# A change to a kernel

A Trainium2 kernel in raw Bass. Each change is traced through the code before it is run; then its result is given, and at the end why.

## The inputs

From the reference program:

~~~python
D_MODEL = 1024
BATCH = 1
SEQ = 1024
DEPTH = 1
D_MIX = D_MODEL
D_SGU = D_MIX // 2
SGU_GROUPS = 4
SGU_GROUP_DIM = D_SGU // SGU_GROUPS
CHUNK = 128
N_HEADS = 8
HEAD_DIM = (D_MIX - D_SGU) // N_HEADS
N_KV_HEADS = 2
GQA_GROUP = N_HEADS // N_KV_HEADS
ROT_DIM = HEAD_DIM // 4
ROPE_THETA = 500000.0
IDX_HEADS = 8
IDX_DIM = 64
TOPK_MAX = 256
Q_BLOCK = 128
D_FF = 4 * D_MODEL
EPS = 1e-6
COL_SIZES = (D_SGU, D_SGU,
             N_HEADS * HEAD_DIM,
             N_KV_HEADS * HEAD_DIM,
             N_KV_HEADS * HEAD_DIM,
             IDX_HEADS * IDX_DIM,
             IDX_DIM,
             IDX_HEADS)
D_IN = sum(COL_SIZES)
_first_inputs = first_inputs
_narrow_inputs = first_inputs
RWKV_WIDTH = D_MODEL // 2
RWKV_HEAD = 64
RWKV_HEADS = RWKV_WIDTH // RWKV_HEAD
DECAY_LORA = 64
AAA_LORA = 64
GATE_LORA = 128
LNX_EPS = 64e-5
DECAY_SCALE = math.exp(-0.5)
SSM_WIDTH = D_MODEL // 2
SSM_GROUP = 16
SSM_GROUPS = SSM_WIDTH // SSM_GROUP
SSM_STATE = 64
def setup_inputs(seed=0):
    out = dict(first_inputs(seed))
    for name, value in second_inputs(seed + 1).items():
        if name != "x":
            out[name + "_2"] = value
    return out
def setup_inputs(seed=0):
    import zlib
    import numpy as np
    out = dict(_drawn_inputs(seed))
    spreads = {}
    factors = {}
    for name, (base, spread) in spreads.items():
        noise = np.random.default_rng([zlib.crc32(name.encode()), seed]).standard_normal(out[name].shape)
        drawn = base * np.exp(spread * noise) if base else spread * noise
        out[name] = __import__('jax').numpy.asarray(drawn.astype(out[name].dtype))
    for name, factor in factors.items():
        out[name] = (out[name] * factor).astype(out[name].dtype)
    return out
~~~

## The kernel

This version passes the check below. Parts that the changes do not touch are left out, as marked.

~~~python
from contextlib import ExitStack, nullcontext
import numpy as np
import concourse.bass as bass
from concourse import mybir
P = 128
S = 1024
D = 1024
HALF = 512
KT = D // P
NT = S // P
D_SGU = 512
HEADS = 8
HD = 64
# ... lines 14 to 19 left out
SHIFT_TILES = 14
GATE_TILES = 16
SSM_TILES = 16
# ... lines 23 to 37 left out
COLS = [
# ... lines 39 to 44 left out
COL_AT = {}
# ... lines 46 to 61 left out
        self.sem = nc.alloc_semaphore(name) if ctx is None else ctx.enter_context(nc.semaphore(name))
# ... lines 63 to 66 left out
    def __init__(self, of, base, every=1):
        self.sem, self.of, self.base, self.every = of.sem, of, base, every
    def at(self, count):
        return self.of.n + self.base + self.every * count
class Core:
    def __init__(self, nc, ctx, dram):
        self.nc, self.ctx, self.dram = nc, ctx, dram
        self.names, self.shared, self.passing = {}, {}, None
        self.ring_order, self.ring_turn = [], 0
        self.psum = ctx.enter_context(nc.psum_tensor("psum", [P, 8, HALF], F32))
        self.ring = self.sbuf(ctx, "weight_ring", [P, RING, KT * P])
        self.cols = self.sbuf(ctx, "cols", [P, N_COLS])
# ... lines 79 to 89 left out
        self.acc_free = self.flag("acc_free")
        self.posted = self.flag("posted")
# ... lines 92 to 101 left out
        self.pe_done = self.flag("pe_done")
        self.load_done = self.flag("load_done")
# ... lines 104 to 114 left out
    def pair(self, ctx, name, shape):
# ... lines 116 to 133 left out
        at = COL_AT[name][0] + t
        return self.cols[:, at:at + n]
    def const(self, name):
        at, n = CONST_AT[name]
        return self.consts[:, at:at + n]
class Chain:
    def __init__(self, eng, of):
        self.eng, self.of, self.n = eng, of, of.n
# ... lines 142 to 151 left out
    sem, value = chain
# ... lines 153 to 161 left out
def prefetch(sp, K, after, used0, total):
    if after is None:
        return
    weights, cols = after
# ... lines 166 to 169 left out
def rms_norm(nc, K, ctx, src, tiles, out, gain, bias=None, add=None, size=None, eps="eps",
             side=None, store=None):
    size = size or tiles * P
    with ExitStack() as ctx:
        sq = K.sbuf(ctx, "squares", [P, 2, S])
        odd = K.sbuf(ctx, "odd_squares", [P, S])
# ... lines 176 to 180 left out
        with nc.Block(no_gpsimd_drain=True) as block:
            if side or store is not None:
                @block.sync
                def _(sp):
                    if side:
                        sp.dma_start(side[0], side[1]).then_inc(K.load_done.sem, 16)
# ... lines 187 to 277 left out
def opening(nc, K, x, of, cos, sin, room, w_val):
    LATER = 2 * KT
    FIRST_BY_PE, ALTERNATE = KT + 1, 3
    psum = K.psum
    with ExitStack() as ctx:
# ... lines 283 to 285 left out
        part, row, sq = room[:, 0, :], room[0:1, 1, :], room[:, 2:4, :]
# ... lines 287 to 297 left out
        _, after = K.turn_of_ring()
        by_pe = [s for s in range(FIRST_BY_PE, LATER) if (s - FIRST_BY_PE) % 2 == 0 or s > FIRST_BY_PE + 2 * (ALTERNATE - 1)]
        by_dve = [s for s in range(LATER) if s not in by_pe]
        at = {}
# ... lines 302 to 308 left out
        with nc.Block(no_gpsimd_drain=True) as block:
            @block.sync
            def _(sp):
                sp.dma_start(K.cols[:], K.dram["cols"]).then_inc(K.setup.sem, 16)
                sp.dma_start(K.consts[:], K.dram["consts"]).then_inc(K.setup.sem, 16)
                sp.dma_start(pos_i[:], K.dram["positions"].broadcast_to([P, S])).then_inc(K.load_done.sem, 16)
# ... lines 315 to 317 left out
                for s in range(LATER):
                    if s >= RING:
                        wait_emptied(sp, s - RING)
                    sp.dma_start(K.ring[:, s % RING, :], K.dram["w_ada"][s]).then_inc(K.slab_loaded[s % RING].sem, 16)
                sp.dma_start(w_val, K.dram["w_val"]).then_inc(w_val_landed.sem, 16)
                weights, cols = after
                for slot in range(RING):
                    wait_emptied(sp, LATER - RING + slot)
                    sp.dma_start(K.ring[:, slot, 0:cols], weights[slot]).then_inc(K.slab_loaded[slot].sem, 16)
            @block.tensor
            def _(pe):
                def add_to_row(standing, moving, first, last):
                    for h in range(2):
                        mm = pe.matmul(psum[0:1, 2 + h, :], standing, moving[:, h * HALF:(h + 1) * HALF], start=first,
                                       stop=last)
                        if last:
                            mm.then_inc(K.pe_done.sem, 1)
# ... lines 335 to 355 left out
                mm.then_inc(K.pe_done.sem, 1)
# ... lines 357 to 365 left out
                mm.then_inc(K.pe_done.sem, 1)
                K.stay_busy(pe, 0, 14)
            @block.vector
            def _(dve):
# ... lines 370 to 390 left out
                dve.tensor_copy(rows_again.rearrange("p (a i) -> p a i", i=16),
                                K.const("ident")[0:16, 0:16].unsqueeze(1).broadcast_to([16, 8, 16])).then_inc(rows_ready, 1)
# ... lines 393 to 407 left out
                dve.wait_ge(K.pe_done.sem, pe0 + 1)
                c.step(dve.tensor_tensor(out=K.mod[:, 0:KT], in0=psum[:, 6, 0:KT], in1=K.col("b_ada", 0, KT), op=ALU.add))
                dve.wait_ge(K.pe_done.sem, pe0 + 4)
# ... lines 411 to 419 left out
            def _(act):
# ... lines 421 to 423 left out
                act.sem_inc(K.acc_free.sem, 2)
                act.sem_inc(K.posted.sem, 2)
# ... lines 426 to 443 left out
                for h in range(2):
                    act.wait_ge(K.pe_done.sem, pe0 + 2 + h)
                    act.activation(row[:, h * HALF:(h + 1) * HALF], psum[0:1, 2 + h, :], ACT.Copy).then_inc(row_kept.sem, 1)
# ... lines 447 to 456 left out
SIGNED = 2
# ... lines 458 to 466 left out
TURN = 16
# ... lines 468 to 473 left out
def rotate_and_score(nc, K, x, parts, rot, cos, sin, packed, partner, score, val, w_idx, w_val, bits):
    N = 10
    weights = [K.dram["w_rot"][t] for t in ROT_ORDER]
    high, low = parts
    psum = K.psum
    used0, loaded0 = K.slab_used.n + RING, [f.n for f in K.slab_loaded]
    ahead, after = K.turn_of_ring()
# ... lines 481 to 485 left out
    with ExitStack() as ctx:
# ... lines 487 to 514 left out
        with nc.Block(no_gpsimd_drain=True) as block:
            @block.sync
            def _(sp):
# ... lines 518 to 520 left out
                def load_mod(q):
                    if q < FIRST_BY_RING:
                        if q >= 4:
                            sp.wait_ge(mod_added.sem, mod_added.n + q - 3)
                        sp.dma_start(slots[q % 4], K.dram["w_ada"][2 * KT + q]).then_inc(landed[q % 4].sem, 16)
# ... lines 526 to 531 left out
                    sp.dma_start(K.ring[:, slot, :], K.dram["w_ada"][2 * KT + q]).then_inc(K.slab_loaded[slot].sem, 16)
# ... lines 533 to 547 left out
            def _(pe):
                def score_pair(p):
# ... lines 550 to 553 left out
                    for i in (2 * p, 2 * p + 1):
                        b, h = steps[i]
                        rows, n = slice((h % 2) * HD, (h % 2 + 1) * HD), (b + 1) * P
# ... lines 557 to 571 left out
                for t in range(N):
                    pe.wait_ge(K.slab_split.sem, split0 + t + 1)
                    if t >= 2:
                        pe.wait_ge(K.acc_free.sem, kept0 + t - 1)
# ... lines 576 to 591 left out
            def _(act):
# ... lines 593 to 609 left out
                for t in range(N):
# ... lines 611 to 616 left out
                    act.activation(rot[:, t, :], two(2 * (t % 2)), ACT.Copy).then_inc(K.acc_free.sem, 1)
# ... lines 618 to 620 left out
            def _(pool):
                def pack(t):
                    at = 2 * TURN * GROUPS[group_of[t]].index(t)
                    pool.wait_ge(K.acc_free.sem, kept0 + t + 1)
# ... lines 625 to 656 left out
            def _(dve):
# ... lines 658 to 661 left out
                def rotate(g):
                    tiles = GROUPS[g]
                    rows, other = slice(0, 2 * TURN * len(tiles)), partner
                    dve.wait_ge(rows_packed, 32 * (tiles[-1] + 1))
                    dve.stream_shuffle(other[rows], packed[rows, :], PARTNER).then_inc(swapped, 1)
                    dve.wait_ge(swapped, g + 1)
                    dve.tensor_tensor(out=packed[rows, :], in0=packed[rows, :], in1=cos[rows, :], op=ALU.mult).then_inc(times_cos, 1)
                    dve.tensor_tensor(out=other[rows], in0=other[rows], in1=sin[rows, :], op=ALU.mult).then_inc(times_sin, 1)
                    dve.wait_ge(times_cos, g + 1)
                    dve.wait_ge(times_sin, g + 1)
                    dve.tensor_tensor(out=packed[rows, :], in0=packed[rows, :], in1=other[rows], op=ALU.subtract).then_inc(rotated, 1)
# ... lines 673 to 742 left out
def select_and_gate(nc, K, parts, merged, score, bits, rot, found, cos, sin, packed):
# ... lines 744 to 752 left out
    ahead, after = K.turn_of_ring()
    assert ahead
    with ExitStack() as ctx:
# ... lines 756 to 767 left out
        most, side, grow = (K.sbuf(ctx, n, [P, SIGNED]) for n in ("most_less", "side", "to_next"))
# ... lines 769 to 791 left out
        with nc.Block(no_gpsimd_drain=True) as block:
            @block.sync
            def _(sp):
                sp.dma_start(w[:], K.dram["w_spatial"]).then_inc(K.load_done.sem, 16)
                sp.dma_start(bias[:], K.dram["b_spatial"].broadcast_to([P, 4, P])).then_inc(K.load_done.sem, 16)
# ... lines 797 to 815 left out
            def _(pe):
                def tokens(n, k, first, last):
                    slot, cols, at = k // 2, slice(k % 2 * D_SGU, (k % 2 + 1) * D_SGU), slice(n * P, (n + 1) * P)
# ... lines 819 to 834 left out
                def sum_mod():
# ... lines 836 to 839 left out
                    mm.then_inc(K.pe_done.sem, 1)
# ... lines 841 to 897 left out
            def _(act):
                def gelu_gate(t):
                    act.wait_ge(K.slab_used.sem, used0 + RING + RING + t + 1)
                    act.wait_ge(K.pe_done.sem, pe0 + 1)
# ... lines 902 to 953 left out
            def _(pool):
# ... lines 955 to 988 left out
                def rotate_last(part):
                    rows, other = packed[turned_rows, :], partner[turned_rows, :]
# ... lines 991 to 1032 left out
            def _(dve):
# ... lines 1034 to 1075 left out
                def add_mod_bias():
                    dve.wait_ge(K.pe_done.sem, pe0 + 1)
# ... lines 1078 to 1151 left out
def attend(nc, K, rot, val, never, found, out, gated):
# ... lines 1153 to 1170 left out
    with ExitStack() as ctx:
# ... lines 1172 to 1189 left out
        psum = K.psum
# ... lines 1191 to 1228 left out
        with nc.Block(no_gpsimd_drain=True) as block:
# ... lines 1230 to 1254 left out
            def _(pe):
                def logits(p):
                    pair = (2 * p, 2 * p + 1)
                    b = steps[2 * p][0]
                    n = (b + 1) * P
                    for lo in range(0, n, HALF):
                        w = min(HALF, n - lo)
                        for i in pair:
# ... lines 1263 to 1265 left out
                            rows = slice((u % 2) * HD, (u % 2 + 1) * HD)
# ... lines 1267 to 1468 left out
def mix_and_ffn(nc, K, x_twin, room_twin, hid_twin, weights, x_from, w_up, w_down, gain, bias, first, x_dram, kept, out=None, shared_block=None):
# ... lines 1470 to 1472 left out
    ahead, after = K.turn_of_ring()
# ... lines 1474 to 1476 left out
    psum = K.psum
# ... lines 1478 to 1481 left out
    def tiles(buf, i, n=1):
# ... lines 1483 to 1518 left out
    with ExitStack() as ctx:
# ... lines 1520 to 1647 left out
        with nc.Block(no_gpsimd_drain=True) if shared_block is None else nullcontext(shared_block) as block:
            @block.sync
            def _(sp):
# ... lines 1651 to 1778 left out
                for n in range(STEPS):
# ... lines 1780 to 1785 left out
                    if 50 <= n < 50 + RING and after is not None:
                        slab, cols = n - 50, after[1]
                        sp.dma_start(K.ring[:, slab, 0:cols], after[0][slab]).then_inc(K.slab_loaded[slab].sem, 16)
# ... lines 1789 to 1810 left out
            def _(pe):
# ... lines 1812 to 1893 left out
                def up(what, i):
                    side, slot, of, bank = {
# ... lines 1896 to 2751 left out
def shift_and_features(nc, K, h, parts, parts_dram, decay_dram, gate_dram, mag, s5_dram, w_ahead, block):
    dram = K.dram
    high, low = parts
    gate, bonus = h[:, 0:WT, :], h[:, WT:2 * WT, :]
    N = SHIFT_TILES + GATE_TILES
    psum = K.psum
    used0, loaded0 = K.slab_used.n + RING, [f.n for f in K.slab_loaded]
    high0, split0, tile0 = K.slab_high.n - 2, K.slab_split.n - 2, K.tile_split.n - 2 * KT
    free0, mixed0, load0 = K.acc_free.n + 2, K.posted.n + 2, K.load_done.n
    pe_sem, act_sem, dve_sem = K.pe_done.sem, K.act_done.sem, K.dve_done.sem
    pe0, act0, dve0 = K.pe_done.n, K.act_done.n, K.dve_done.n
    ahead, after = K.turn_of_ring()
    assert ahead
    PE_EVENTS = [("gate", j, g) for j in range(WT) for g in range(2)]
    ACT_EVENTS = ["gate_in", "decay_in"] + [("gate", j, g) for j in range(WT) for g in range(2)]
    DVE_EVENTS = ["one_less"]
    for j in range(WT):
        PE_EVENTS += [("rates", j, 0)] + ([("bonus", j - 1)] if j else []) + [("rates", j, 1), ("sums", j)]
# ... lines 2770 to 2778 left out
    PE_EVENTS.append(("bonus", WT - 1))
    ACT_EVENTS += ["dt", "sin", "cos", "half", "exp_small"]
    pe_at, act_at, dve_at = ({e: base + n + 1 for n, e in enumerate(events)}
                             for base, events in ((pe0, PE_EVENTS), (act0, ACT_EVENTS), (dve0, DVE_EVENTS)))
    EARLY, LATE = 6 * 16, 3 * 16
    with ExitStack() as ctx:
        def buf(name, shape):
            return K.sbuf(ctx, name, list(shape))
        w_high = K.sbuf(ctx, "weight_high", [P, 2, KT * P], F32R)
        w_low = K.sbuf(ctx, "weight_low", [P, 2, KT * P], F32R)
        zm = buf("z_mixed", (P, 7, S))
        up = buf("lora_up", (P, 2, W2))
        no_reset = buf("no_reset", (P, HALF))
        one_less = buf("one_less_mu", (P, SHIFT_TILES))
        end = buf("decay_end", (P, WT, S // CH))
        feature = buf("features", (P, 10, 2, HALF))
        kk, norm, k_mod, b, run, tmp, rate, a, e0, e1 = (feature[:, n] for n in range(10))
        M, B = SSM_TILES, BLOCK
        dt, are, small, em, theta, turns, cos, sin, half, t0, t1, nr, ar, ai, rden, cr, ci = (
# ... lines 2798 to 2805 stand in the diff
        flat = feature[:].rearrange("p a g f -> p (a g f)")
        win = flat[:, 0:2 * M * B * 16].rearrange("p (o s m c) -> p o s m c", o=2, s=M, m=B)
        table = flat[:, 0:2 * M * P].rearrange("p (o s f) -> p o s f", o=2, s=M)
        q = flat[:, 2 * M * P:2 * M * P + 2 * M * PW * 16].rearrange("p (o s m c) -> p o s m c", o=2, s=M, m=PW)
        rest = flat[:, 2 * M * P + 2 * M * PW * 16:]
        b1, b2, t16 = (rest[:, n * M * 16:(n + 1) * M * 16].rearrange("p (s c) -> p s c", s=M) for n in range(3))
        pw = rest[:, 3 * M * 16:3 * M * 16 + 2 * M * PW].rearrange("p (o s n) -> p o s n", o=2, s=M)
        power = rest[:, 3 * M * 16 + 2 * M * PW:3 * M * 16 + 2 * M * PW + 20 * M].rearrange("p (o m s) -> p o m s", o=2, m=10)
        spare = zm[:, 2:7, :].rearrange("p t s -> p (t s)")
        product = spare[:, 0:M * PW * 16].rearrange("p (s m c) -> p s m c", s=M, m=PW)
        turned_stage = spare[:, 3 * S:5 * S].rearrange("p (n f) -> p n f", n=4)
# ... lines 2817 to 2822 stand in the diff
        LOADS = 2 * 4 + 8
        def wide(x, n):
            return x.unsqueeze(2).broadcast_to([P, M, n])
        early = [K.shared_flag(f"landed_{g}") for g in range(2)]
# ... lines 2827 to 2830 left out
        def of_heads(odd):
            return slice(odd * HD, (odd + 1) * HD)
        def sums_of(g, odd):
            return psum[of_heads(odd ^ g), 6 + odd, :]
# ... lines 2835 to 2839 left out
        def at(g):
            return slice(g * HALF, (g + 1) * HALF)
# ... lines 2842 to 2850 left out
        def wait_mixed(eng, n):
            eng.wait_ge(K.posted.sem, mixed0 + n + 1)
# ... lines 2853 to 2855 left out
        with nullcontext():
            @block.vector
            def _(dve):
# ... lines 2859 to 2867 left out
                def mix(n):
                    t, to = SHIFT_ORDER[n], zm[:, room_of(n), 1:S]
                    dve.wait_ge(K.acc_free.sem, free0 + n + 1)
                    dve.scalar_tensor_tensor(out=to, in0=banks(n).rearrange("p b f -> p (b f)")[:, 0:S - 1],
                                             scalar=K.col("mu", t), in1=to, op0=ALU.mult, op1=ALU.add) \
                        .then_inc(K.posted.sem, 1)
# ... lines 2874 to 2886 left out
                    done(("before", j, g), dve.tensor_tensor(out=tmp[:, g, :], in0=run[:, g, :], in1=rate[:, g, :],
                                                             op=ALU.subtract))
                def guard(j, g):
                    dve.wait_ge(pe_sem, pe_at["sums", j])
# ... lines 2891 to 2988 left out
                def inputs_scaled():
                    dve.wait_ge(K.load_done.sem, s5_load0 + 16 * LOADS)
# ... lines 2991 to 2994 left out
                def spread(x, n):
                    return x[:].unsqueeze(2).broadcast_to([P, M, n, 16])
                def powers(o, n):
                    return pw[:, o, :, 0:n].unsqueeze(3).broadcast_to([P, M, n, 16])
                def inputs_to_state(o):
# ... lines 3000 to 3004 left out
                    c.step(dve.tensor_tensor(out=win[:, o], in0=spread(x, B), in1=powers(0, B), op=ALU.mult))
                    c(dve.tensor_tensor(out=product[:, :, 0:B], in0=spread(y, B), in1=powers(1, B), op=ALU.mult))
                    c(dve.tensor_tensor(out=win[:, o], in0=win[:, o], in1=product[:, :, 0:B], op=op))
                    made["win", o] = c.n
                def state_to_outputs(o):
                    if o == 0:
                        c(dve.tensor_scalar(c_im[:], c_im[:], -1.0, None, op0=ALU.mult))
                    x, y, op = ((c_re, c_im, ALU.add), (c_im, c_re, ALU.subtract))[o]
                    c.step(dve.tensor_tensor(out=q[:, o], in0=spread(x, PW), in1=powers(0, PW), op=ALU.mult))
                    c(dve.tensor_tensor(out=product, in0=spread(y, PW), in1=powers(1, PW), op=ALU.mult))
# ... lines 3015 to 3025 stand in the diff
                    c(dve.tensor_copy(power[:, 1, 0, :], sin[:]))
                    for m in range(1, 10):
                        pc, ps = power[:, 0, m - 1, :], power[:, 1, m - 1, :]
# ... lines 3029 to 3033 left out
                def first_phases():
                    dve.wait_ge(win_turned.sem, win_turned.n + 2)
                    c(dve.memset(table[:, 0, :, 0:1], 1.0))
                    c(dve.memset(table[:, 1, :, 0:1], 0.0))
                def more_phases(m, parts_of=(0, 1)):
# ... lines 3039 to 3041 left out
                    part = product.rearrange("p s m c -> p (s m c)")[:, 0:M * n].rearrange("p (s n) -> p s n", n=n)
                    for o in parts_of:
                        x, y, op = ((er, ei, ALU.subtract), (ei, er, ALU.add))[o]
                        c(dve.tensor_tensor(out=table[:, o, :, n:2 * n], in0=x, in1=pc, op=ALU.mult))
                        c(dve.tensor_tensor(out=part, in0=y, in1=ps, op=ALU.mult))
# ... lines 3047 to 3056 stand in the diff
                for n in range(N):
                    if n + 2 < N:
                        split_w(n + 2)
# ... lines 3060 to 3063 left out
                    if n < SHIFT_TILES:
# ... lines 3065 to 3089 left out
                    if n in (23, 24):
                        state_to_outputs(n - 23)
                    if n == 25:
                        first_phases()
# ... lines 3094 to 3104 stand in the diff
            def _(sp):
                def load(n):
                    sp.wait_ge(K.slab_split.sem, split0 + n - RING + 1)
                    sp.dma_start(K.ring[:, n % RING, :],
                                 dram["w_shift"][SHIFT_ORDER[n]] if n < SHIFT_TILES else dram["w_gates"][n - SHIFT_TILES]) \
# ... lines 3110 to 3142 left out
                def load_state_space():
                    sp.wait_ge(act_sem, act_at["a", WT - 1, 1])
                    for to, name in ((b_re, "b_re"), (b_im, "b_im"), (c_re, "c_re"), (c_im, "c_im")):
                        for g in range(2):
                            rows = slice(g * HD, (g + 1) * HD)
                            sp.dma_start(to[rows], dram[name][rows, :, g * 16:(g + 1) * 16]).then_inc(K.load_done.sem, 16)
                    d_at = COL_AT["d_skip"][0]
# ... lines 3150 to 3156 stand in the diff
                    for half in range(2):
                        sp.dma_start(decay_dram[:, 2 * j + half, :], end[half * HD:(half + 1) * HD, j, :]) \
                            .then_inc(decay_stored.sem, 16)
                sp.dma_start(up[:], dram["lora_up"]).then_inc(K.load_done.sem, 16)
                sp.dma_start(no_reset[:], dram["r_consts"][:, R_AT["no_reset"][0]:R_AT["no_reset"][0] + HALF]) \
# ... lines 3162 to 3164 left out
                for n in range(N):
# ... lines 3166 to 3177 left out
                    if n >= SHIFT_TILES:
                        t = n - SHIFT_TILES
                        sp.wait_ge(K.acc_free.sem, free0 + n + 1)
                        sp.dma_start(gate_dram[t], stage(t)).then_inc(gates_stored[t % 2].sem, 16)
                    if n == 15:
                        load_state_space()
                    if n in (22, 23):
                        sp.wait_ge(stage_copied.sem, stage_copied.n + 4 * (n - 21))
                        sp.dma_start(win_dram[:, n - 22], turned_stage).then_inc(stage_stored.sem, 16)
# ... lines 3187 to 3200 stand in the diff
                    sp.wait_ge(late[g].sem, late0[g] + LATE * WT)
                    sp.wait_ge(gates_stored[g].sem, gates0[g] + 16 * (GATE_TILES // 2 - 1))
                sp.wait_ge(decay_stored.sem, decay_stored.n + 32 * WT)
            @block.tensor
            def _(pe):
                c = Chain(pe, K.pe_done)
                def product(n, inside=None):
                    pe.wait_ge(K.slab_split.sem, split0 + n + 1)
                    if n < SHIFT_TILES + 2:
                        wait_mixed(pe, n - 2)
                    else:
                        pe.wait_ge(K.acc_free.sem, free0 + n - 1)
                    for k in range(KT):
                        if k == KT // 2 and inside:
                            inside()
                        cols = slice(k * P, (k + 1) * P)
                        for m, (w, x) in enumerate(((w_high, high), (w_high, low), (w_low, high))):
                            for g in range(2):
                                mm = pe.matmul(banks(n)[:, g, :], w[:, n % 2, cols], x[:, k, at(g)],
                                               start=(k == 0 and m == 0), stop=(k == KT - 1 and m == 2))
                    mm.then_inc(K.slab_used.sem, 1)
                def part_of_half(n, g, k):
                    cols = slice(k * P, (k + 1) * P)
                    whi, wlo = w_ahead[n]
                    for m, (w, x) in enumerate(((whi, high), (whi, low), (wlo, high))):
                        mm = pe.matmul(banks(n)[:, g, :], w[:, cols], x[:, k, at(g)],
# ... lines 3227 to 3243 left out
                def rates(j, g):
                    cols = slice(j * P, (j + 1) * P)
                    if j or g:
                        pe.wait_ge(act_sem, act_at["a", j - (g == 0), 1 - g])
                    pe.matmul(psum[:, 4, :], up[0:64, 0, cols], zm[0:64, 0, at(g)], start=True, stop=True)
                    c.step(pe.matmul(psum[:, 5, :], up[64:128, 0, cols], zm[64:128, 0, at(g)], start=True, stop=True))
                def sums_by_quadrant(of):
                    for g in range(2):
                        for odd in range(2):
                            rows = of_heads(odd)
                            mm = pe.matmul(sums_of(g, odd), K.const("head_ones")[rows, rows], of[rows, g, :], start=True, stop=True)
# ... lines 3255 to 3263 left out
                def turn_win(o):
                    pe.wait_ge(dve_sem, made["win", o])
                    if o:
                        pe.wait_ge(stage_copied.sem, stage_copied.n + 4)
                    for s in range(M):
# ... lines 3269 to 3282 stand in the diff
                    column = (n - 4) // 3
                    if n >= 2:
# ... lines 3285 to 3292 stand in the diff
                    if n in (2, 3):
                        for j in (2 * n - 4, 2 * n - 3):
                            for g in range(2):
# ... lines 3296 to 3307 left out
            def _(act):
# ... lines 3309 to 3311 left out
                def keep(n):
                    wait_used(act, n)
                    if n < SHIFT_TILES:
# ... lines 3315 to 3320 left out
                        act.activation(zm[:, room_of(n), :], banks(n), ACT.Identity, scale=one_less[:, t:t + 1]) \
                            .then_inc(K.acc_free.sem, 1)
                    else:
                        t = n - SHIFT_TILES
# ... lines 3325 to 3330 left out
                        act.activation(stage(t), banks(n), ACT.Sigmoid).then_inc(K.acc_free.sem, 1)
# ... lines 3332 to 3347 left out
                    act.wait_ge(dve_sem, dve_at["before", j, g])
# ... lines 3349 to 3366 left out
                    for name, x in (("sin", sin), ("cos", cos), ("half", half)):
                        done(name, act.activation(x[:], x[:], ACT.Sin))
                    done("exp_small", act.activation(t0[:], small[:], ACT.Exp))
                def copy_stage(turn, ready, rows):
# ... lines 3371 to 3379 stand in the diff
                    if n == 16:
                        done("dt", act.activation(dt[:], K.col("log_dt", 0, M), ACT.Exp))
                        angles()
                    if n == 22:
# ... lines 3384 to 3392 stand in the diff
                    if n == 1:
                        wait_mixed(act, 1)
                        done("decay_in", act.activation(zm[0:64, 0, :], zm[0:64, 0, :], ACT.Tanh))
                    if n in (2, 3):
# ... lines 3397 to 3400 left out
                    if n >= 3 and j < WT:
# ... lines 3402 to 3405 left out
                            square(j, 0)
                            square(j, 1)
                            exps(j, 0)
                        if i == 2:
# ... lines 3410 to 3417 stand in the diff
        f.n += many
    for n in range(N):
        K.slab_loaded[n % RING].n += 16
def split_proj(dve, K, n, w_parts):
# ... lines 3422 to 3426 left out
def rwkv_chunks(nc, K, parts_dram, con, decay, y, bonus, gate, room, more_room, u_tokens, u_dram, block, w_parts):
    H, LEVELS = HEADS, 4
    TURNS = 4
    with ExitStack() as ctx:
        def buf(name, shape):
            return K.sbuf(ctx, name, list(shape))
# ... lines 3433 to 3455 left out
        low = buf("a_low", (P, H, CH))
# ... lines 3457 to 3474 left out
        psum = K.psum
# ... lines 3476 to 3487 left out
        def bank_heads(bank, n=HD):
# ... lines 3489 to 3496 left out
        def wait_u2(eng):
            eng.wait_ge(K.pe_done.sem, K.pe_done.n)
            eng.wait_ge(table_stored.sem, table_stored.n)
            eng.wait_ge(K.load_done.sem, K.load_done.n)
        with nullcontext():
            @block.sync
            def _(sp):
# ... lines 3504 to 3506 left out
                sp.wait_ge(K.pe_done.sem, K.pe_done.n)
# ... lines 3508 to 3518 left out
            def _(pe):
                def pair(n, rows, first, j, c):
# ... lines 3521 to 3525 left out
                def scores(n, jj):
# ... lines 3527 to 3542 left out
                    for jp in range(2):
                        j = 2 * jj + jp
                        for c in range(2):
                            for odd in range(2):
                                cols = slice(jp * 256 + c * P, jp * 256 + (c + 1) * P)
# ... lines 3548 to 3707 left out
                def variance(n):
                    pe.wait_ge(squared, n + 1)
                    pe.wait_ge(upper_x_made, min(n + 2, NT))
                    pe.matmul(psum[:, 3, :], K.const("head_ones"), sq[:], start=True, stop=True).then_inc(var_ready, 1)
# ... lines 3712 to 3875 left out
            def _(dve):
                wait_u2(dve)
                dve.memset(z[:, 0], 0.0).then_inc(z_made, 1)
                dve.scalar_tensor_tensor(out=centre[:], in0=K.const("head_ones"), scalar=-1.0 / HD,
                                         in1=K.const("ident"), op0=ALU.mult, op1=ALU.add).then_inc(centre_made, 1)
                def mask_scores(n, jj):
                    dve.wait_ge(abde_ready, 2 * n + jj + 1)
                    for odd in range(2):
                        bank = ((6, 7), (4, 5))[jj][odd]
                        dve.tensor_tensor(
# ... lines 3886 to 3889 left out
                            .broadcast_to([P, 2, 2, P]), op=ALU.mult).then_inc(abde_masked, 1)
# ... lines 3891 to 4024 left out
            def _(pool):
                ident = K.const("ident")
# ... lines 4027 to 4030 left out
                def eyes(n):
                    if n >= 2:
                        pool.wait_ge(x2_ready, 2 * (n - 1))
                    pool.tensor_copy(T[:, n % 2], eye[:].unsqueeze(1).broadcast_to([P, H, CH])).then_inc(eye_made, 1)
# ... lines 4035 to 4069 left out
BLOCK = 8
PW = BLOCK + 1
N_MASKS = (N_R - S) // P
def u2_tokens(nc, K, parts, room, con, decay, decay_dram, block):
    high, low = parts
    used0, loaded0 = K.slab_used.n, [f.n for f in K.slab_loaded]
    ahead, after = K.turn_of_ring()
    assert ahead and WT == RING
    with ExitStack() as ctx:
# ... lines 4079 to 4088 left out
        with nullcontext():
            @block.sync
            def _(sp):
# ... lines 4092 to 4095 left out
                for half, rows in enumerate((slice(0, HD), slice(HD, P))):
# ... lines 4097 to 4100 left out
                    sp.dma_start(decay[rows], chunk_decay[half]).then_inc(K.load_done.sem, 16)
# ... lines 4102 to 4122 left out
            def _(pe):
                for i, k in enumerate(reversed(range(KT))):
                    pe.wait_ge(K.slab_split.sem, split0 + i + 1)
                    at = slice(k * P, (k + 1) * P)
                    for m in range(BLOCK):
                        j = BLOCK - 1 - m
                        if i == 0 and m in (0, 2):
                            pe.wait_ge(K.acc_free.sem, K.acc_free.n + 1 + m // 2)
# ... lines 4131 to 4133 left out
                        if i == KT - 1:
                            mm.then_inc(K.pe_done.sem, 1)
# ... lines 4136 to 4138 left out
            def _(act):
                for m in range(BLOCK):
                    act.wait_ge(K.pe_done.sem, ready0 + m + 1)
# ... lines 4142 to 4153 left out
def rwkv_output(nc, K, out, y, parts, w_parts, g_a, gate_dram, s5, s5_dram, u_dram, last_tile, block):
    N, B = KT, BLOCK
    _, table, q, win_t, toeplitz = s5
    win_dram, table_dram, q_dram, lag_dram = s5_dram
    weights = K.dram["w_rwkv_proj"]
    psum = K.psum
# ... lines 4160 to 4162 left out
    ahead, after = K.turn_of_ring()
    assert ahead
    LOADS, BY_ACT = 2 + 2 * B, 2
    late_rounded = K.shared_flag("y_tiles_rounded_by_dve")
    squared, normed, var_copied = (last_tile[n] for n in ("squared", "normed", "var_copied"))
    with nullcontext():
# ... lines 4169 to 4189 left out
        with nullcontext():
            @block.sync
            def _(sp):
# ... lines 4193 to 4211 left out
                sp.wait_ge(K.load_done.sem, load0 + 16 * LOADS)
# ... lines 4213 to 4218 left out
            def _(pe):
# ... lines 4220 to 4239 left out
                for n in range(2, N):
                    pe.wait_ge(K.slab_split.sem, split0 + n + 1)
                    pe.wait_ge(K.acc_free.sem, free0 + n - 1)
# ... lines 4243 to 4248 left out
            def _(act):
# ... lines 4250 to 4259 left out
                for n in range(N):
                    wait_used(act, n)
                    act.activation(out[:, n, :], banks(n).rearrange("p b f -> p (b f)"), ACT.Copy) \
                        .then_inc(K.acc_free.sem, 1)
            @block.vector
            def _(dve):
# ... lines 4266 to 4286 left out
                for n in range(N):
# ... lines 4288 to 4290 left out
                    dve.wait_ge(K.acc_free.sem, free0 + n + 1)
                    dve.tensor_tensor(out=out[:, n, :], in0=out[:, n, :], in1=g_a[:, n, :], op=ALU.mult) \
                        .then_inc(K.posted.sem, 1)
# ... lines 4294 to 4299 left out
def ssm_blocks(nc, K, s5, u, y, block):
    mag, table, q, win_t, toeplitz = s5
    N, B, QUADS = SSM_TILES, BLOCK, SSM_TILES // 4
    psum = K.psum
    with ExitStack() as ctx:
# ... lines 4305 to 4313 left out
        at, last_four = {}, {"outputs_ready": out_ready, "y_made": y_made}
# ... lines 4315 to 4317 left out
        with nullcontext():
# ... lines 4319 to 4359 left out
            def _(pe):
# ... lines 4361 to 4369 left out
                def state_inputs(four):
# ... lines 4371 to 4373 left out
                    for o in range(2):
                        bank = 2 * (four % 2) + o
                        for i in range(4):
                            s = 4 * four + i
                            for g in range(2):
                                rows = slice(g * HD, (g + 1) * HD)
# ... lines 4380 to 4391 left out
                def add_states(four):
                    if four == 0:
                        pe.wait_ge(q_landed.sem, q_landed.n + 16)
                    for o in range(2):
                        pe.wait_ge(K.dve_done.sem, at["states", four, o])
                        for g in range(2):
                            rows = slice(g * HD, (g + 1) * HD)
# ... lines 4399 to 4416 left out
                pe.wait_ge(K.acc_free.sem, K.acc_free.n + 2)
# ... lines 4418 to 4462 left out
def combine(nc, K, ya, yb, ys, gate, gate_dram, last_four, block):
    N, ACCS, width = 2 * KT, 3, WT * P
# ... lines 4465 to 4470 left out
    psum = K.psum
    weights = [K.dram["w_glu"][n // 2 + KT * (n % 2)] for n in range(N)]
    ahead, after = K.turn_of_ring()
# ... lines 4474 to 4478 left out
    with ExitStack() as ctx:
# ... lines 4480 to 4488 left out
        with nullcontext():
# ... lines 4490 to 4502 left out
            def _(pe):
# ... lines 4504 to 4506 left out
                def slab(n):
                    if n >= ACCS:
                        pe.wait_ge(K.acc_free.sem, accfree0 + n - ACCS + 1)
# ... lines 4510 to 4530 left out
                def last_slab():
                    pe.wait_ge(K.acc_free.sem, accfree0 + LAST - ACCS + 1)
# ... lines 4533 to 4544 left out
            def _(act):
# ... lines 4546 to 4552 left out
                for n in range(LAST):
                    t = n // 2
                    act.wait_ge(K.slab_used.sem, used0 + RING + n + 1)
                    if n % 2 == 0:
                        act.activation(halves(yb[:, t, :]), acc(n), ACT.Identity, bias=bias(t, 0)).then_inc(K.acc_free.sem, 1)
                    else:
                        if t >= 2:
                            act.wait_ge(K.posted.sem, post0 + t - 1)
                        act.activation(halves(stage[:, t % 2, :]), acc(n), ACT.Sigmoid, bias=bias(t, 1)) \
                            .then_inc(K.acc_free.sem, 1)
                act.wait_ge(K.posted.sem, post0 + KT - 2)
# ... lines 4564 to 4566 left out
                act.activation(stage[:, 1, HALF:S], acc(LAST)[:, 1, :], ACT.Sigmoid, bias=bias(KT - 1, 1)) \
                    .then_inc(K.acc_free.sem, 1)
            @block.vector
            def _(dve):
# ... lines 4571 to 4576 left out
                def gate_value(t):
                    dve.wait_ge(landed[t // 2].sem, landed0[t // 2] + 16)
                    dve.wait_ge(K.acc_free.sem, accfree0 + 2 * t + 1)
# ... lines 4580 to 4592 left out
                for n in range(LAST):
# ... lines 4594 to 4597 left out
                    else:
                        dve.wait_ge(K.acc_free.sem, accfree0 + n + 1)
                        mix(n // 2, slice(0, S), n // 2 + 1).then_inc(K.posted.sem, 1)
                dve.wait_ge(half_passed, 1)
                mix(KT - 1, slice(0, HALF), KT)
                dve.wait_ge(K.acc_free.sem, accfree0 + N)
                mix(KT - 1, slice(HALF, S), KT + 1).then_inc(K.posted.sem, 1)
# ... lines 4605 to 4609 left out
def build(nc, dram):
    with ExitStack() as ctx:
        K = Core(nc, ctx, dram)
        full, narrow = KT * P, WT * P
        K.ring_order = [
            (dram["w_ada"], full), ([dram["w_rot"][t] for t in ROT_ORDER], full), (dram["w_v"], full),
            (dram["w_out"], full), ([dram["w_shift"][t] for t in SHIFT_ORDER], full), (dram["w_u2"], full),
            (dram["w_rwkv_proj"], narrow), ([dram["w_glu"][n // 2 + KT * (n % 2)] for n in range(2 * KT)], narrow),
            (dram["w_out2"], full),
        ]
        K.passing = []
# ... lines 4621 to 4646 left out
        with ExitStack() as mid:
# ... lines 4648 to 4655 left out
            s5_dram = [nc.dram_tensor(name, shape, F32).ap() for name, shape in (
# ... lines 4657 to 4665 left out
        with ExitStack() as sm:
            y = K.sbuf(sm, "y", [P, WT, S])
            with ExitStack() as rw:
                M = SSM_TILES
# ... lines 4670 to 4711 left out
        at, n = CONST_AT[name]
# ... lines 4713 to 4725 left out
def lay_out(x):
# ... lines 4727 to 4746 left out
    cols = np.concatenate([columns(vec[name]) for name, _ in COLS], axis=1)
# ... lines 4748 to 4764 left out
    same = r // CH == c // CH
    def put(name, m, i=0):
        at = R_AT[name][0] + i * m.shape[1]
# ... lines 4768 to 4798 left out
def kernel(**inputs):
# ... lines 4800 to 4803 left out
    dram = {k[3:]: nc.dram_tensor(k, a.shape, mybir.dt.from_np(a.dtype), kind="ExternalInput").ap()
            for k, a in arrays.items()}
    name, shape = _OUT
    dram["out"] = nc.dram_tensor(name, shape, F32, kind="ExternalOutput").ap()
# ... lines 4808 to 4810 left out
~~~

## The check

Each version is built for the chip and then run in the instruction-level simulator with its race detector on. The run must end, and the outputs must be finite and agree with the reference within bounds. A version can fail by a data race, a semaphore race, a deadlock, NaN or inf, wrong values, a read of memory that it has not written, or a refusal by the build. The simulator fills memory that was never written with NaN and refuses most reads of bytes that still belong to an earlier tile.

## Change 1, to the kernel above

~~~diff
--- before.py
+++ after.py
@@ -2798,8 +2798,8 @@
             buf(n, (P, M)) for n in (
                 "dt", "are", "dt_are", "expm1", "theta", "theta_turns", "cos_theta", "sin_theta", "sin_half", "s5_t0",
                 "s5_t1", "nr", "abar_re", "abar_im", "rden", "coef_re", "coef_im"))
-        skip = buf("skip_by_group", (16, 2, 4, 4))
-        skip_at = no_reset[0:16].rearrange("p (g s c) -> p g s c", g=2, s=M)
+        skip = buf("skip_by_group", (HD + 16, 4, 4))
+        skip_at = no_reset[:, 0:M * 16].rearrange("p (s c) -> p s c", s=M)
         b_re, b_im, c_re, c_im = (up[:].rearrange("p o f -> p (o f)")[:, n * M * 16:(n + 1) * M * 16]
                                   .rearrange("p (s c) -> p s c", s=M) for n in range(4))
         a_im = K.col("a_im", 0, M)
@@ -2817,6 +2817,12 @@
         win_turned, lag_made, stage_copied, skip_added, stage_stored, made_stored = (K.shared_flag(n) for n in (
             "s5_turned", "s5_lag_made", "s5_copied", "s5_skip_added", "s5_stage_stored", "s5_stored"))
         table_stored = K.shared_flag("s5_table_stored")
+        def lag_rows(g, s):
+            at = ((g + s) % 2) * HD
+            return slice(at, at + 16)
+        def lag_columns(s):
+            at = s // 2 % 4 * P
+            return slice(at, at + P)
         s5_load0 = K.load_done.n + 32
         win_dram, table_dram, q_dram, lag_dram = s5_dram
         made = {}
@@ -3015,11 +3021,12 @@
                     c(dve.tensor_tensor(out=q[:, o], in0=q[:, o], in1=product, op=op))
                     made["q"] = c.n
                 def skip_diagonal():
-                    for g in range(2):
+                    for side in range(2):
+                        rows = lag_rows(side, 0)
                         c(dve.tensor_tensor(
-                            out=skip_at[:, g].rearrange("p (t f) c -> p t f c", f=4),
-                            in0=K.const("ident")[0:16, 0:16].unsqueeze(1).unsqueeze(1).broadcast_to([16, 4, 4, 16]),
-                            in1=skip[:, g].rearrange("p f t -> p t f").unsqueeze(3).broadcast_to([16, 4, 4, 16]),
+                            out=skip_at[rows].rearrange("p (t f) c -> p t f c", f=4),
+                            in0=K.const("ident")[rows, rows].unsqueeze(1).unsqueeze(1).broadcast_to([16, 4, 4, 16]),
+                            in1=skip[rows].rearrange("p f t -> p t f").unsqueeze(3).broadcast_to([16, 4, 4, 16]),
                             op=ALU.mult))
                 def phase_powers():
                     c(dve.tensor_copy(power[:, 0, 0, :], cos[:]))
@@ -3047,10 +3054,12 @@
                         c(dve.tensor_tensor(out=table[:, o, :, n:2 * n], in0=table[:, o, :, n:2 * n],
                                             in1=part, op=op))
                     made["table"] = c.n
-                def add_skip(g):
-                    dve.wait_ge(stage_copied.sem, stage_copied.n + 8 + 4 * (g + 1))
-                    first = turned_stage[0:16].rearrange("p n (s f) -> p (n s) f", f=P)[:, :, 0:16]
-                    dve.tensor_tensor(out=first, in0=first, in1=skip_at[:, g], op=ALU.add).then_inc(skip_added.sem, 1)
+                def add_skip():
+                    dve.wait_ge(stage_copied.sem, stage_copied.n + 16)
+                    for side in range(2):
+                        rows = lag_rows(side, 0)
+                        first = turned_stage[rows].rearrange("p (q n) (s f) -> p (n s) q f", q=2, f=P)[:, :, :, 0:16]
+                        dve.tensor_tensor(out=first, in0=first, in1=skip_at[rows].rearrange("p (s q) c -> p s q c", q=2), op=ALU.add).then_inc(skip_added.sem, 1)
                 done("one_less", dve.tensor_scalar(one_less[:], K.col("mu", 0, SHIFT_TILES), -1.0, 1.0, op0=ALU.mult,
                                                    op1=ALU.add))
                 dve.wait_ge(K.load_done.sem, load0 + 32)
@@ -3094,11 +3103,10 @@
                         for m in range(4):
                             more_phases(m)
                     if n == 26:
-                        add_skip(0)
+                        add_skip()
                         more_phases(4)
                         more_phases(5)
                     if n == 27:
-                        add_skip(1)
                         more_phases(6)
                 K.dve_done.n = c.n
             @block.sync
@@ -3150,7 +3158,7 @@
                     for four in range(4):
                         for g in range(2):
                             row = 32 * four + 16 * g
-                            sp.dma_start(skip[:, g, four, :], dram["cols"][row:row + 16, d_at:d_at + 4]) \
+                            sp.dma_start(skip[lag_rows(g, four), four, :], dram["cols"][row:row + 16, d_at:d_at + 4]) \
                                 .then_inc(K.load_done.sem, 16)
                 def store_decay(j):
                     sp.wait_ge(act_sem, act_at["end", j, 1])
@@ -3187,14 +3195,17 @@
                     if n == 25:
                         sp.wait_ge(dve_sem, made["q"])
                         sp.dma_start(q_dram, q).then_inc(made_stored.sem, 16)
-                    if n in (26, 27):
-                        g = n - 26
-                        sp.wait_ge(skip_added.sem, skip_added.n + g + 1)
-                        sp.dma_start(lag_dram[:, g], turned_stage[0:16]).then_inc(stage_stored.sem, 16)
+                    if n == 26:
+                        sp.wait_ge(skip_added.sem, skip_added.n + 2)
+                        for g in range(2):
+                            for odd in range(2):
+                                of = turned_stage[lag_rows(g, odd), 2 * odd:2 * odd + 2, :].rearrange("p n (s f) -> p (n s) f", f=P)
+                                to = lag_dram[:, g].rearrange("p n (s q f) -> p q (n s) f", q=2, f=P)[:, odd]
+                                sp.dma_start(to, of).then_inc(stage_stored.sem, 16)
                     if n == N - 1:
                         sp.wait_ge(dve_sem, made["table"])
                         sp.dma_start(table_dram, table).then_inc(table_stored.sem, 16)
-                sp.wait_ge(stage_stored.sem, stage_stored.n + 64)
+                sp.wait_ge(stage_stored.sem, stage_stored.n + 96)
                 sp.wait_ge(made_stored.sem, made_stored.n + 16)
                 for g in range(2):
                     sp.wait_ge(early[g].sem, early0[g] + EARLY * WT)
@@ -3269,14 +3280,17 @@
                         mm = pe.transpose(psum[:, 4 + s // 4, (s % 4) * P:(s % 4 + 1) * P],
                                           win[:, o, s].rearrange("p m c -> p (m c)"), K.const("ident"))
                     mm.then_inc(win_turned.sem, 1)
-                def lags(g):
+                def lags():
                     pe.wait_ge(dve_sem, made["q"])
-                    pe.wait_ge(stage_copied.sem, stage_copied.n + 8 + 4 * g)
-                    rows = slice(g * HD, (g + 1) * HD)
-                    for s in range(M):
+                    pe.wait_ge(stage_copied.sem, stage_copied.n + 8)
+                    for pair in range(0, M, 2):
                         for o, x in enumerate((b1, b2)):
-                            mm = pe.matmul(psum[0:16, 4 + s // 4, (s % 4) * P:(s % 4 + 1) * P], x[rows, s, :],
-                                           q[rows, o, s, 0:B, :].rearrange("p m c -> p (m c)"), start=(o == 0), stop=(o == 1))
+                            for s in (pair, pair + 1):
+                                for g in range(2):
+                                    rows = of_heads(g)
+                                    mm = pe.matmul(psum[lag_rows(g, s), 4 + 2 * (s % 2) + s // 8, lag_columns(s)], x[rows, s, :],
+                                                   q[rows, o, s, 0:B, :].rearrange("p m c -> p (m c)"),
+                                                   start=(o == 0), stop=(o == 1))
                     mm.then_inc(lag_made.sem, 1)
                 first_two()
                 for n in range(N):
@@ -3285,8 +3299,8 @@
                         product(n, (lambda: bonus_sums(column - 1)) if n >= 7 and (n - 4) % 3 == 0 and column <= WT else None)
                     if n in (22, 23):
                         turn_win(n - 22)
-                    if n in (25, 26):
-                        lags(n - 25)
+                    if n == 25:
+                        lags()
                     if n == 2:
                         pe.wait_ge(K.load_done.sem, load0 + 32)
                         pe.wait_ge(act_sem, act_at["decay_in"])
@@ -3371,9 +3385,10 @@
                     act.wait_ge(ready[0].sem, ready[0].n + ready[1])
                     if turn:
                         act.wait_ge(stage_stored.sem, stage_stored.n + 16 * turn)
-                    for four in range(4):
-                        act.activation(turned_stage[rows, four, :], psum[rows, 4 + four, :], ACT.Copy) \
-                            .then_inc(stage_copied.sem, 1)
+                    for at in rows:
+                        for four in range(4):
+                            act.activation(turned_stage[at, four, :], psum[at, 4 + four, :], ACT.Copy) \
+                                .then_inc(stage_copied.sem, 1)
                 act.wait_ge(dve_sem, dve_at["one_less"])
                 for n in range(N):
                     keep(n)
@@ -3384,9 +3399,9 @@
                         for g in range(2):
                             act.wait_ge(early[g].sem, early0[g] + EARLY * WT)
                     if n in (22, 23):
-                        copy_stage(n - 22, (win_turned, n - 21), slice(0, P))
-                    if n in (25, 26):
-                        copy_stage(n - 23, (lag_made, n - 24), slice(0, 16))
+                        copy_stage(n - 22, (win_turned, n - 21), (slice(0, P),))
+                    if n == 25:
+                        copy_stage(2, (lag_made, 1), (lag_rows(0, 0), lag_rows(1, 0)))
                     if n == 0:
                         wait_mixed(act, 0)
                         done("gate_in", act.activation(zm[:, 4, :], zm[:, 4, :], ACT.Sigmoid))
@@ -3410,8 +3425,8 @@
                             invert(j)
                             exps(j, 1)
     for f, many in ((K.slab_used, N), (K.slab_high, N - 2), (K.slab_split, N - 2),
-                    (K.acc_free, N), (K.posted, SHIFT_TILES), (K.load_done, 32 + 16 * LOADS), (win_turned, 2), (lag_made, 2), (stage_copied, 16),
-                    (skip_added, 2), (stage_stored, 64), (made_stored, 16), (K.pe_done, len(PE_EVENTS)),
+                    (K.acc_free, N), (K.posted, SHIFT_TILES), (K.load_done, 32 + 16 * LOADS), (win_turned, 2), (lag_made, 1), (stage_copied, 16),
+                    (skip_added, 2), (stage_stored, 96), (made_stored, 16), (K.pe_done, len(PE_EVENTS)),
                     (K.act_done, len(ACT_EVENTS)), (decay_stored, 32 * WT),
                     (early[0], EARLY * WT), (early[1], EARLY * WT), (late[0], LATE * WT), (late[1], LATE * WT),
                     (gates_stored[0], 8 * GATE_TILES), (gates_stored[1], 8 * GATE_TILES)):
~~~

### Trace

1. The diff, hunk by hunk.
 - `skip` goes from [16,2,4,4] to [80,4,4]. `skip_at` goes from 16 rows × 512 columns of `no_reset` to all rows × 256 columns.
 - New helpers are `lag_rows` and `lag_columns`.
 - `skip_diagonal` works on two row sets, and `add_skip` handles both sides in one call behind `stage_copied` +16.
 - DVE calls `add_skip()` at n == 26 only.
 - The skip DMAs land in `lag_rows(g, four)`.
 - SP at n == 26 waits `skip_added` +2 and issues four stores. The final wait becomes +96.
 - `lags()` is one pass over both groups in banks 4–7, called at n == 25 only.
 - `copy_stage` takes a tuple of row slices, and ACT calls it for the lags once.
 - Totals become `lag_made` 1 and `stage_stored` 96. `stage_copied` stays 16 and `skip_added` stays 2.

2. The helpers and the PSUM map. `lag_rows(g, s)` is 0:16 when g+s is even, otherwise 64:80. The bank is `4 + 2 * (s % 2) + s // 8`, with columns `s // 2 % 4 * P`.
 - s=0: g0 goes to bank 4 rows 0:16 and g1 to bank 4 rows 64:80, both in columns 0:128.
 - s=1: g0 goes to bank 6 rows 64:80 and g1 to bank 6 rows 0:16, columns 0:128.
 - s=6 has columns 384:512 of bank 4. s=8 has bank 5, columns 0:128. s=15 has bank 7, columns 384:512.
 
 Each bank and row set receives four chunks of 128 columns. All 512 columns are therefore written before ACT copies a whole bank.

3. Does a `start` clear another open group? For one pair the o=0 matmuls open (bank b, quadrant 0), (b, 2), (b+2, 2) and (b+2, 0). These are four different bank × quadrant regions. The o=1 matmuls finish them before the next pair starts. The next pair's start clears bits of columns already complete, while their data stays, as the Trainium skill's PSUM page says of `first_mm`. Every o=1 therefore adds to its own o=0.

4. Could concurrent row tiles collide? g=0 contracts rows 0–63 and g=1 contracts rows 64–127, so neighbouring matmuls come from different row tiles and write one bank. In bank 4, quadrant 0 receives only g=0 and quadrant 2 only g=1. In bank 6 the assignment is swapped but fixed for every odd s. The Trainium skill's PSUM page quotes a vendor rule against different row tiles in one bank at once. Its measured collision between two TensorE writes is for one bank × quadrant, and no quadrant here ever has two row tiles. The stricter wording leaves some risk, so this stays the riskiest access.

5. Are banks 4–7 free, and are the operands ready? `lags` waits `made["q"]`, which `state_to_outputs(1)` sets on DVE at n=24, and `stage_copied.n + 8`. Those eight are the two four-copy win passes at ACT n=22 and 23, so the transposes have left the banks. Operands `x[rows, s, :]` and `q[rows, ...]` start together at 0 or 64. The single `lag_made` increment sits on the last matmul (s=15, o=1, g=1), and matmuls complete in program order by the TensorE page. That closes the read of every earlier lag.

6. ACT at n=25 waits `lag_made` +1 and then `stage_stored` +32. The only stores issued by then are the two win stores, each 16. The four new stores cannot contribute early, because they need `skip_added`, which needs these copies. The copies add 2×4 to the existing 8, giving 16, which matches the wait and the total. The loop name `at` shadows the outer function only inside `copy_stage`, and its printed body calls no `at()`. Input and output partitions match at 0:16 and 64:80.

7. Skip values: who writes rows 64:80? The load writes `skip[lag_rows(g, four), four, :]` from rows 32*four+16*g.
 - four=0, g=0 goes to 0:16.
 - four=1, g=0 goes to 64:80.
 - four=3, g=1 goes to 0:16.
 
 Each `four` fills both sides. In `skip_diagonal` s = 4t+f, so the parity of s is the parity of f, and the value beside each s belongs to the group stored there. Rows 16:64 are never read. `ident[64:80, 64:80]` is a diagonal block of the identity. Inputs and output start in the same quadrant. There are still eight skip DMAs, so `LOADS` holds at 16.

8. Does the `add_skip` view agree? In `"p (q n) (s f) -> p (n s) q f"` the four stage blocks split as q = s%2 and n = s//8. The n stride is 512 and the inner stride is 128 over 4, so (n s) merges to eight steps of 128, indexed by s//2. `skip_at` viewed as `(s q)` gives 2·(s//2)+q. For s=9: block 2, inner 0, index 4, q=1, against skip slot 9. These agree. The shape is [16,8,2,16], three free dimensions as in `skip_diagonal`. The call to `skip_diagonal` itself is left out. The chained operations that follow it on DVE, with the same number of `c` calls as before, are printed in part.

9. Does writing rows 64:80 of `no_reset` or the stage damage anything? Any full-height use of those columns would already have met the 0:16 rows written before, and columns 256:512 are no longer touched. The stage is `spare` 3072:5120, while `product` ends at 16·9·16 = 2304, so the `more_phases` operations beside `add_skip` do not touch it.

10. The DRAM side. For g=0, odd=1 the source is rows 64:80, blocks 2:4, viewed as [16,8,128] indexed by s//2. The destination splits the old 512 into (s q f) = 2×2×128. Merging n stride 512 with s stride 256 gives eight entries, n·2+s' = s//2, at q=1. For s=13 the old place was n=3, inner 1, and the new index is 6 with q=1, which is the same bytes. The four stores are disjoint. SP waits 32+64 = 96 at the end, equal to the advance of the flag, so no following reader starts on a partial count.

11. Is there a wait cycle? PE at n=25 does product(25) and then `lags`, needing DVE n=24 and ACT n=23. ACT n=25 does keep(25) and then the copies, needing those PE instructions and SP's earlier stores (n=22 and 23). DVE n=26 needs the ACT copies. SP n=26 needs keep(26) and DVE n=26. PE product(26) needs acc_free through keep(24). The removed n=26/27 steps took their own waits with them, and the stronger +16 is met by ACT at n=25. The chain runs forward only.

12. Weighing these: counts, layouts, skip placement and ordering all close. The riskiest new access is the pair of row tiles sharing a bank in `lags`. It is closed by `lag_rows(g, s)` with bank `4 + 2 * (s % 2) + s // 8`, which holds each bank × quadrant to one row tile. The forecast is a pass, with some doubt left for that rule and the lines left out.

Verdict before the run: it passes the check (chance of passing: 84 in 100).

### Result

The version passed the check. It also gave the right result on a Trainium2 chip.

## Why change 1 passed

A near version failed with a data race:

~~~text
PsumBankConflict: PSUM bank conflict (core 0): PE WRITE(psum) and the earlier PE WRITE(psum) both use PSUM bank 4, partitions 64-95, and nothing orders them: the earlier instruction is PE instruction #6026 and engine PE is only synchronized with PE instructions through #5976. PSUM collision: two Tensor Engine matmuls from different row tiles (stationary operands at SBUF partitions 64 and 0, tiling mode 64x32) write the same PSUM bank quadrant (partitions 64-79 and 64-79) without ordering. The PE array runs different row tiles of one tiling mode concurrently; on trn2 this is NRT error 1004 (PSUM_COLLISION) at 4 or more fp32 columns per matmul and silently wrong sums at 1-2 columns.
[cut]
~~~

From that version to this one:

~~~diff
--- before.py
+++ after.py
@@ -2821,4 +2821,7 @@
             at = ((g + s) % 2) * HD
             return slice(at, at + 16)
+        def lag_columns(s):
+            at = s // 2 % 4 * P
+            return slice(at, at + P)
         s5_load0 = K.load_done.n + 32
         win_dram, table_dram, q_dram, lag_dram = s5_dram
@@ -3056,6 +3059,6 @@
                     for side in range(2):
                         rows = lag_rows(side, 0)
-                        first = turned_stage[rows].rearrange("p n (s f) -> p (n s) f", f=P)[:, :, 0:16]
-                        dve.tensor_tensor(out=first, in0=first, in1=skip_at[rows], op=ALU.add).then_inc(skip_added.sem, 1)
+                        first = turned_stage[rows].rearrange("p (q n) (s f) -> p (n s) q f", q=2, f=P)[:, :, :, 0:16]
+                        dve.tensor_tensor(out=first, in0=first, in1=skip_at[rows].rearrange("p (s q) c -> p s q c", q=2), op=ALU.add).then_inc(skip_added.sem, 1)
                 done("one_less", dve.tensor_scalar(one_less[:], K.col("mu", 0, SHIFT_TILES), -1.0, 1.0, op0=ALU.mult,
                                                    op1=ALU.add))
@@ -3197,6 +3200,6 @@
                         for g in range(2):
                             for odd in range(2):
-                                of, to = (at.rearrange("p n (s q f) -> p q (n s) f", q=2, f=P)[:, odd]
-                                          for at in (turned_stage[lag_rows(g, odd)], lag_dram[:, g]))
+                                of = turned_stage[lag_rows(g, odd), 2 * odd:2 * odd + 2, :].rearrange("p n (s f) -> p (n s) f", f=P)
+                                to = lag_dram[:, g].rearrange("p n (s q f) -> p q (n s) f", q=2, f=P)[:, odd]
                                 sp.dma_start(to, of).then_inc(stage_stored.sem, 16)
                     if n == N - 1:
@@ -3286,5 +3289,5 @@
                                 for g in range(2):
                                     rows = of_heads(g)
-                                    mm = pe.matmul(psum[lag_rows(g, s), 4 + s // 4, (s % 4) * P:(s % 4 + 1) * P], x[rows, s, :],
+                                    mm = pe.matmul(psum[lag_rows(g, s), 4 + 2 * (s % 2) + s // 8, lag_columns(s)], x[rows, s, :],
                                                    q[rows, o, s, 0:B, :].rearrange("p m c -> p (m c)"),
                                                    start=(o == 0), stop=(o == 1))
~~~

The easiest place to break was `lags()`. Its matmuls for g=0 and g=1 take `x[rows, s, :]` from partitions 0–63 and 64–127, two row tiles, and nothing separates neighbouring ones.

The line that keeps it right is `psum[lag_rows(g, s), 4 + 2 * (s % 2) + s // 8, lag_columns(s)]`. Even s goes to banks 4 and 5, odd s to 6 and 7. So in banks 4 and 5 partitions 0–15 take only g=0 and 64–79 only g=1; in banks 6 and 7 it is the reverse. Each bank quadrant used has one row tile.

The near version wrote `4 + s // 4`. There s=0, g=1 and s=1, g=0 both land in bank 4, partitions 64–79. The message names that conflict: stationary operands at partitions 64 and 0, bank 4, partitions 64–79, unordered. Which s the named instruction served is not printed; the first pair is likely.

The deciding rule, one row tile of a tiling mode per bank quadrant at a time, is in the message and in the skill's PSUM page (measured). That page also quotes a vendor rule forbidding different row tiles a whole bank; the simulator pass does not settle it, and the correct chip run shows only that this kernel ran right.

The changed `add_skip` view and the store's `2 * odd:2 * odd + 2` follow the new placement.

The trace in hindsight. The forecast was right. Step 4 decided it: "no quadrant here ever has two row tiles" recounts correctly for the lag matmuls in banks 4 to 7, and the near version's message confirms that this was the danger. The view indices of steps 8 and 10 also recount: s=9 gives index 4, q=1, and s=13 gives index 6, q=1.

One number in step 8 is false: s=9 goes to bank 4 + 2 + 1 = 7 and so to stage block 3, not "block 2". Its inner place, index and q are right, so the agreement it found holds. 

The result settles the doubt step 4 left, for this kernel only: the run on the chip gave right values with two row tiles in different quadrants of one bank. Step 7 rested on the left-out call to `skip_diagonal`, and step 9 inferred the use of `no_reset` rows 64:80 from the old rows 0:16; the pass supports both.

To carry over. When small matmuls with stationary operands at different start partitions are packed into shared PSUM banks, list for each bank and 32-partition quadrant which row tile writes it, and follow any new placement through the copies, adds and stores that read it.
